# A change to a kernel

A Trainium2 kernel in raw Bass. Each change is traced through the code before it is run; then its result is given, and at the end why.

## The inputs

From the reference program:

~~~python
D_MODEL = 1024
BATCH = 1
SEQ = 256
DEPTH = 2
CHUNK = 64
PLE_DIM = 256
EPS = 1e-6
N_EVEN = (DEPTH + 1) // 2
N_ODD = DEPTH // 2
MIX_WIDTH = D_MODEL
A_HEADS = 8
A_HEAD_DIM = MIX_WIDTH // 2 // A_HEADS
A_WIDTH = A_HEADS * A_HEAD_DIM
GMLP_BLOCK = 128
B_WIDTH = MIX_WIDTH - A_WIDTH
CONV_W = 3
AB_IN = 2 * A_WIDTH + 3 * B_WIDTH
C_HEAD_DIM = 128
C_HEADS = D_MODEL // C_HEAD_DIM
C_WIDTH = C_HEADS * C_HEAD_DIM
D_FF = ((8 * D_MODEL // 3 + 127) // 128) * 128
N_EXPERTS = 8
TOP_K = 2
E_FF = 7 * D_MODEL // 2
kernel_name = "hybrid_gmlp_shortconv_hgrn2_moe_trunk"
_drawn_inputs = setup_inputs
def setup_inputs(seed: int = 0) -> dict:
    key = jax.random.key(seed)
    ks = iter(jax.random.split(key, 32))
    f32 = jnp.float32
    def nrm(shape, scale):
        return jax.random.normal(next(ks), shape, f32) * scale
    return {
        "x": nrm((BATCH, SEQ, D_MODEL), 1.0),
        "p": nrm((DEPTH, BATCH, SEQ, PLE_DIM), 1.0),
        "norm_g": 1.0 + nrm((DEPTH, 4, D_MODEL), 0.1),
        "w_in_ab": nrm((N_EVEN, D_MODEL, AB_IN), D_MODEL ** -0.5),
        "a_ln_g": 1.0 + nrm((N_EVEN, A_WIDTH), 0.1),
        "a_ln_b": nrm((N_EVEN, A_WIDTH), 0.1),
        "a_ws": nrm((N_EVEN, A_HEADS, GMLP_BLOCK, GMLP_BLOCK), GMLP_BLOCK ** -0.5),
        "a_bs": 1.0 + nrm((N_EVEN, A_HEADS, GMLP_BLOCK), 0.1),
        "b_conv": nrm((N_EVEN, CONV_W, B_WIDTH), CONV_W ** -0.5),
        "w_out_ab": nrm((N_EVEN, MIX_WIDTH, D_MODEL), MIX_WIDTH ** -0.5),
        "ffn_w_gu": nrm((N_EVEN, D_MODEL, 2 * D_FF), D_MODEL ** -0.5),
        "ffn_w_down": nrm((N_EVEN, D_FF, D_MODEL), D_FF ** -0.5),
        "w_in_c": nrm((N_ODD, D_MODEL, 4 * C_WIDTH), D_MODEL ** -0.5),
        "lb_param": nrm((DEPTH, C_WIDTH), 0.5),
        "c_onorm_g": 1.0 + nrm((N_ODD, C_WIDTH), 0.1),
        "w_out_c": nrm((N_ODD, C_WIDTH, D_MODEL), C_WIDTH ** -0.5),
        "w_router": nrm((N_ODD, D_MODEL, N_EXPERTS), D_MODEL ** -0.5),
        "b_router": nrm((N_ODD, N_EXPERTS), 0.01),
        "e_w_gu": nrm((N_ODD, N_EXPERTS, D_MODEL, 2 * E_FF), D_MODEL ** -0.5),
        "e_w_down": nrm((N_ODD, N_EXPERTS, E_FF, D_MODEL), E_FF ** -0.5),
        "ple_w_proj": nrm((DEPTH, PLE_DIM, D_MODEL), PLE_DIM ** -0.5),
        "ple_w_gate": nrm((DEPTH, D_MODEL, D_MODEL), D_MODEL ** -0.5),
    }
def setup_inputs(seed=0):
    import zlib
    import numpy as np
    out = dict(_drawn_inputs(seed))
    spreads = {}
    factors = {}
    for name, (base, spread) in spreads.items():
        noise = np.random.default_rng([zlib.crc32(name.encode()), seed]).standard_normal(out[name].shape)
        drawn = base * np.exp(spread * noise) if base else spread * noise
        out[name] = __import__('jax').numpy.asarray(drawn.astype(out[name].dtype))
    for name, factor in factors.items():
        out[name] = (out[name] * factor).astype(out[name].dtype)
    return out
~~~

## The kernel

This version passes the check below. Parts that the changes do not touch are left out, as marked.

~~~python
from contextlib import ExitStack
import concourse.bass as bass
from concourse import mybir
ALU = mybir.AluOpType
ACT = mybir.ActivationFunctionType
AXX = mybir.AxisListType.X
F32 = mybir.dt.float32
F32R = mybir.dt.float32r
BF16 = mybir.dt.bfloat16
I32 = mybir.dt.int32
U8 = mybir.dt.uint8
P = 128
# ... lines 13 to 19 left out
def trunk(nc, x_d, pT_d, columns_d, norm_g, w_in_ab, a_ln_g, a_ln_b, wsT_d, w_out_ab, ffn_w_gu,
# ... lines 21 to 45 left out
    with ExitStack() as ctx:
# ... lines 47 to 63 left out
        before = sb("before", [P, P], BF16)
# ... lines 65 to 846 left out
            hold(6, 0)
            for t in range(T):
                for j in range(4):
                    if t == 0 and j == 2:
                        turn_x(4, 1, True)
                    seg(G_MOE + 1 + j, OUT_FINAL + j // 2, j % 2, t, j % 2 == 0, j % 2 == 1, 5 * T, j % 2 == 1,
                        last_item * EU + EU)
        @block.scalar
        def _(act):
            def hi(g, turns=0):
                for s in range(2):
                    part = slice(s * HW, (s + 1) * HW)
                    if g >= RING:
                        act.wait_ge(used, turns * 2 * RING + (2 * (g - RING) + s + 1))
                    act.wait_ge(raw_full[raw_slot(g)][s], raw_count(g, turns))
                    act.activation(w_hi[:, g % RING, part], raw_part(g, s), ACT.Copy).then_inc(hi_done, 1)
            def product(g, turns=0):
                act.wait_ge(used, turns * 2 * RING + 2 * g)
            def his(a, b):
                for g in range(a, b):
                    hi(g)
            def xT_half(t, n, v, b, final=False):
                act.wait_ge(xT_psum, 2 * T * n + 2 * t + b + 1)
                if v is None:
                    act.activation(xT_hi[:, HK * b:HK * (b + 1), t * P:(t + 1) * P],
                                   PS[:, tile_bank(t, final) + b, :].rearrange("p (k c) -> p k c", k=HK),
                                   ACT.Copy).then_inc(xT_act, 1)
                    return
                for j in range(HK):
                    kt, src = HK * b + j, PS[:, tile_bank(t, final) + b, j * P:(j + 1) * P]
                    m = act.activation(xT_hi[:, kt, t * P:(t + 1) * P], src, ACT.Copy,
                                       scale=vcol[:, v + kt:v + kt + 1])
                m.then_inc(xT_act, 1)
            def xT(t, n, v, final=False):
                for b in range(2):
                    xT_half(t, n, v, b, final)
            def square_y(t, c, src):
                act.activation(junk[:, t * D + c * N:t * D + (c + 1) * N], src, ACT.Square, scale=ROOT,
                               accum_out=ss[:, 2 * c + t:2 * c + t + 1]).then_inc(y_squared, 1)
            def square_psum(t, c):
                square_y(t, c, PS[:, 4 + 2 * t + c, :])
            def square_x(t):
                act.activation(junk[:, t * D:(t + 1) * D], x[:, t, :], ACT.Square, scale=ROOT,
                               accum_out=ss[:, 4 + t:5 + t]).then_inc(ss_ready, 1)
            def square_half(t, c):
                act.wait_ge(x_ready, x_count(3, t, c))
                act.activation(junk[:, t * D + c * N:t * D + (c + 1) * N], x[:, t, c * N:(c + 1) * N], ACT.Square, scale=ROOT,
                               accum_out=ss[:, 2 * c + t:2 * c + t + 1]).then_inc(ss_ready, 1)
            def by_tile(dst, src, func, n, signal):
                act.wait_ge(rstd_ready, T * n + T)
                for t in range(T):
                    m = act.activation(dst[:, t, :], src[:, t, :], func, scale=rstd(n, t))
                m.then_inc(signal, 1)
            act.dma_start(vcol[:, 0:V_ON], columns_d).then_inc(columns_full, 16)
            act.wait_ge(consts, 1)
            act.activation(sg[:, 0:1], ones[:, 0:1], ACT.Copy)
            act.wait_ge(columns_full, 16)
            xT_half(0, 0, V_N00, 0)
            hi(0)
            xT_half(0, 0, V_N00, 1)
            his(1, 3)
            xT(1, 0, V_N00)
            hi(3)
            for t in range(T):
                square_x(t)
            act.wait_ge(router_full, 32)
            for k in range(KT):
                m = act.activation(wr[:, k, :], wr[:, k, :], ACT.Copy, scale=vcol[:, V_N12 + k:V_N12 + k + 1])
            m.then_inc(wr_scaled, 1)
            act.wait_ge(exp_ask, 1)
            act.activation(lbc[:, 0:2, :], lbc[:, 2:4, :], ACT.Exp).then_inc(exp_done, 1)
            his(4, 7)
            product(G_AB + 2)
            by_tile(av, PS[:, 0:2, :], ACT.Gelu_apprx_tanh, 0, v_gelu)
            his(7, 9)
            product(G_AB + 4)
            by_tile(xb, PS[:, 2:4, :], ACT.Copy, 0, xb_ready)
            his(9, 12)
            product(G_AB + 8)
            by_tile(bg, PS[:, 6:8, :], ACT.Copy, 0, bg_ready)
            act.wait_ge(cT_psum, 1)
            act.activation(cT[:, :, 2:SEQ + 2], PS[:, 2:4, :].rearrange("p b (k s) -> p (b k) s", k=2),
                           ACT.Copy).then_inc(cT_ready, 1)
            his(12, 14)
            product(G_AB + 9)
            act.wait_ge(ybT_ready, 1)
            act.activation(xT_hi[:, HK:KT, :], ybT, ACT.Copy).then_inc(yb_act, 1)
            product(G_AB + 10)
            by_tile(uu, PS[:, 0:2, :], ACT.Gelu_apprx_tanh, 0, u_ready)
            act.wait_ge(yT_psum, 1)
            act.activation(xT_hi[:, 0:HK, :], PS[:, 0:2, :].rearrange("p b (k s) -> p (b k) s", k=2),
                           ACT.Copy).then_inc(ya_act, 1)
            his(14, 17)
            for c in range(2):
                act.wait_ge(y_half, Y_OUT + c + 1)
                square_psum(0, c)
            hi(17)
            xT(0, 1, V_N02)
            for c in range(2):
                product(G_OUT + 3 + c)
                square_psum(1, c)
            square_x(0)
            his(18, 20)
            xT(1, 1, V_N02)
            square_x(1)
            def silu(b):
                for t in range(T):
                    m = act.activation(sg[:, t * 256:(t + 1) * 256], PS[:, 2 * (b % 2) + t, 0:256], ACT.Silu,
                                       scale=rstd(1, t))
                m.then_inc(silu_done, 1)
            def hT(n, b):
                act.wait_ge(hT_psum, n)
                act.activation(hT_hi[:, :], PS[:, b, :], ACT.Copy).then_inc(hT_act, 1)
            product(G_FFN + 2)
            act.wait_ge(rstd_ready, 2 * T)
            silu(0)
            hi(20)
            hT(1, 0)
            hi(21)
            product(G_FFN + 4)
            silu(1)
            hi(22)
            hT(2, 2)
            hi(23)
            his(24, 26)
            product(G_FFN + 7)
            silu(2)
            hi(26)
            hT(3, 0)
            def ffn_block(j, it):
                hi(27 + 3 * j, it)
                hi(28 + 3 * j, it)
                product(G_FFN + 10 + 3 * j, it)
                silu(3 + j)
                hi(29 + 3 * j, it)
            with act.Fori(0, PAIRS) as it:
                for j in range(2):
                    ffn_block(j, it)
                    hT(2 * it + (j + 4), 2 * ((3 + j) % 2))
            ffn_block(0, PAIRS)
            hT(FB - 1, 2)
            ffn_block(1, PAIRS)
            act.wait_ge(hT_psum, FB)
            act.activation(hT_last[0], PS[:, 0, :].rearrange("p (k c) -> p k c", k=HK), ACT.Copy).then_inc(hT_act, 1)
            def pT(n):
                act.wait_ge(p_full, 16 * n)
                act.activation(pT_split[n - 1][0], pT_in.rearrange("p (k c) -> p k c", c=P), ACT.Copy).then_inc(pT_act, 1)
            def gate(t, c, final=False):
                act.activation(embeds[1 if final else 0][:, t, c, :], PS[:, tile_bank(t, final) + c, :], ACT.Sigmoid).then_inc(gate_act, 1)
            product(G_PLE0 - 2)
            pT(1)
            for c in range(2):
                act.wait_ge(y_half, Y_FFN + c + 1)
                square_psum(0, c)
            act.wait_ge(y_half, Y_FFN + 3)
            square_psum(1, 0)
            product(G_PLE0)
            square_psum(1, 1)
            xT(0, 2, None)
            his(51, 52)
            product(G_PLE0 + 1)
            xT(1, 2, None)
            his(52, 54)
            for t in range(T):
                if t:
                    his(54, 56)
                for c in range(2):
                    if t == 0:
                        act.wait_ge(y_half, Y_PLE0 + c + 1)
                    else:
                        product(G_PLE0 + 3 + 2 * c)
                    gate(t, c)
# ... lines 1019 to 1021 left out
            his(56, 59)
            product(G_INC + 2)
            by_tile(f_nat[:, :, 0:N], PS[:, 0:2, :], ACT.Copy, 2, f_evac)
            his(59, 61)
            product(G_INC + 4)
            by_tile(f_nat[:, :, N:D], PS[:, 2:4, :], ACT.Copy, 2, f_evac)
            his(61, 62)
# ... lines 1029 to 1034 left out
            his(62, 65)
            product(G_INC + 8)
            by_tile(q_nat[:, :, N:D], PS[:, 2:4, :], ACT.Copy, 2, q_evac)
            hi(65)
# ... lines 1039 to 1042 left out
            hi(66)
            product(G_INC + 10)
            by_tile(iv[:, :, 0:N], PS[:, 0:2, :], ACT.Copy, 2, i_evac)
            hi(67)
# ... lines 1047 to 1056 left out
            his(68, 70)
# ... lines 1058 to 1070 left out
            hi(70)
# ... lines 1072 to 1076 left out
            for t in range(T):
# ... lines 1078 to 1082 left out
                if t == 0:
                    hi(71)
                    act.wait_ge(onorm_full, 16)
                    xT(0, 4, V_ON)
            his(72, 74)
# ... lines 1088 to 1100 left out
            hi(74)
# ... lines 1102 to 1109 left out
            hi(75)
            scale_x(1)
            hi(76)
# ... lines 1113 to 1131 left out
            hi(77)
# ... lines 1133 to 1135 left out
            def item(i, last, first=False):
                product(G_MOE + 2, i * EU)
                unit_silu()
                hi(G_MOE + 7, i * EU)
                if first:
                    hi(G_MOE + 8)
                output(G_MOE + 4, i * EU)
                if first:
                    hi(G_MOE + 9)
                hT(i * EU + (FB + 1), 2)
                if not first:
                    hi(G_MOE + 8, i * EU)
                    hi(G_MOE + 9, i * EU)
# ... lines 1149 to 1152 left out
                def unit(u, end):
                    for q in (10, 11, 12):
                        hi(G_MOE + q, i * EU + u)
# ... lines 1156 to 1162 left out
                    hi(G_MOE + 13, i * EU + u)
                    hi(G_MOE + 14, i * EU + u)
                    hT(i * EU + u + (FB + 2), 2)
                    hi(G_MOE + 15, i * EU + u)
# ... lines 1167 to 1174 left out
                if not last:
                    for q in (4, 5, 6):
                        hi(G_MOE + ITEM + q, i * EU)
            hi(G_MOE + 6)
# ... lines 1179 to 1197 left out
            hi(G_MOE + 4, ended)
# ... lines 1199 to 1211 left out
        def _(dve):
# ... lines 1213 to 1221 left out
            def lo_half(g, s, turns=0):
                part = slice(s * HW, (s + 1) * HW)
                dve.wait_ge(hi_done, turns * 2 * RING + (2 * g + s + 1))
                dve.tensor_tensor(w_lo[:, g % RING, part], raw_part(g, s), w_hi[:, g % RING, part].bitcast(F32),
                                  ALU.subtract).then_inc(lo_done, 1)
            def lo(g, turns=0):
                for s in range(2):
                    lo_half(g, s, turns)
            def los(a, b):
                for g in range(a, b):
                    lo(g)
# ... lines 1233 to 1279 left out
                    dve.scalar_tensor_tensor(out=xc, in0=yx[:, t, c, :] if stage == 4 else yg[t][:, c, :], scalar=y_rstd(t), in1=xc,
                                             op0=ALU.mult, op1=ALU.add).then_inc(x_ready, 1)
            def xT_half(t, n, v, b, final=False):
                dve.wait_ge(xT_act, 2 * T * (5 if final else n) + 2 * t + b + 1)
                if v is None:
                    part = (slice(None), slice(HK * b, HK * (b + 1)), slice(t * P, (t + 1) * P))
                    dve.tensor_tensor(xT_lo[part], PS[:, tile_bank(t, final) + b, :].rearrange("p (k c) -> p k c", k=HK),
                                      xT_hi[part].bitcast(F32), ALU.subtract).then_inc(xT_ready, 1)
                    return
                for j in range(HK):
                    kt, src = HK * b + j, PS[:, tile_bank(t, final) + b, j * P:(j + 1) * P]
                    dst, up = xT_lo[:, kt, t * P:(t + 1) * P], xT_hi[:, kt, t * P:(t + 1) * P].bitcast(F32)
                    m = dve.scalar_tensor_tensor(out=dst, in0=src, scalar=vcol[:, v + kt:v + kt + 1],
                                                 in1=up, op0=ALU.mult, op1=ALU.subtract)
                m.then_inc(xT_ready, 1)
            def xT(t, n, v, final=False):
                for b in range(2):
                    xT_half(t, n, v, b, final)
            dve.memset(cT[:, :, 0:2], 0.0)
            dve.wait_ge(columns_full, 16)
            xT_half(0, 0, V_N00, 0)
            lo(0)
            xT_half(0, 0, V_N00, 1)
            los(1, 3)
            xT(1, 0, V_N00)
            lo(3)
            norm_x(0, 0)
            norm_x(0, 1)
            l0, l1 = vcol[:, V_LB0:V_LB0 + 8], vcol[:, V_LB1:V_LB1 + 8]
            step(dve.tensor_tensor(lbc[:, 0, :], l0, l1, ALU.max))
            step(dve.tensor_tensor(lbc[:, 2, :], l0, lbc[:, 0, :], ALU.subtract))
            step(dve.tensor_tensor(lbc[:, 3, :], l1, lbc[:, 0, :], ALU.subtract))
            dve.sem_inc(exp_ask, 1)
            dve.wait_ge(seg_in, 2)
            ii, ir, cmp = iota_c[:, :].bitcast(I32), rt[:, 0:P].bitcast(I32), rt[:, P:2 * P]
            xr_ = rt[:, 2 * P:3 * P].bitcast(I32)
            step(dve.tensor_copy(marks[:, 0:1], ir[:, 0:1]))
            for k in range(3):
                emit(dve.tensor_scalar(marks[:, k + 1:k + 2], marks[:, 0:1], (-float(ROWS), float(P - ROWS), float(ROWS))[k],
                                       None, ALU.add))
            step(dve.tensor_tensor(xr_, ii, ir, ALU.bitwise_xor))
            step(dve.tensor_tensor(cmp, ii, ir, ALU.is_gt))
            step(dve.tensor_copy(rt[:, 0:P], xr_))
            step(dve.tensor_tensor(cmp, cmp, rt[:, 0:P], ALU.mult))
            for lv in range(7):
                dve.tensor_scalar(seg[:, lv, :], cmp, float(2 ** lv), None, ALU.is_ge)
            step(dve.tensor_copy(rt[:, 0:P], ii))
            step(dve.tensor_copy(iota_c[:, :], rt[:, 0:P]))
            dve.wait_ge(exp_done, 1)
            step(dve.tensor_tensor(lbc[:, 2, :], lbc[:, 0, :], lbc[:, 1, :], ALU.add))
            step(dve.reciprocal(lbc[:, 3, :], lbc[:, 2, :]))
            step(dve.tensor_tensor(lbc[:, 0, :], lbc[:, 0, :], lbc[:, 3, :], ALU.mult))
            step(dve.tensor_tensor(lbc[:, 1, :], lbc[:, 1, :], lbc[:, 3, :], ALU.mult))
            step(dve.tensor_tensor(lbc[:, 2, :], lbc[:, 0, :], lbc[:, 1, :], ALU.add))
            step(dve.tensor_tensor(lbc[:, 0, :], lbc[:, 2, :], lbc[:, 0, :], ALU.subtract))
            step(dve.tensor_scalar(lbc[:, 1, :], lbc[:, 0, :], -1.0, 1.0, ALU.mult, ALU.add))
            los(4, 8)
            dve.wait_ge(ws_full, 16)
            dve.memset(wsT[64:P, :, 0:64], 0.0).then_inc(s_wsE, 1)
            heads = "p t (h d) -> p (t h) d"
            AG = T * AH
            m1, m2 = rt[:, 0:AG], rt[:, AG:2 * AG]
            dve.wait_ge(v_gelu, 1)
            vh, ch, qh = av.rearrange(heads, h=AH), vc.rearrange(heads, h=AH), sq.rearrange(heads, h=AH)
            step(dve.tensor_reduce(m1, vh, AXX, ALU.add))
            step(dve.tensor_scalar(m1, m1, 1.0 / AD, None, ALU.mult))
            step(dve.tensor_tensor(ch, vh, m1.unsqueeze(2).broadcast_to([P, AG, AD]), ALU.subtract))
            lo(8)
            dve.wait_ge(xb_ready, 1)
            dve.wait_ge(used, 2 * (G_AB + 6))
            for t in range(T):
                m = dve.scalar_tensor_tensor(out=xb[:, t, :], in0=PS[:, 4 + t, :], scalar=rstd(0, t), in1=xb[:, t, :],
                                             op0=ALU.mult, op1=ALU.mult)
            m.then_inc(c_ready, 1)
            step(dve.tensor_tensor(qh, ch, ch, ALU.mult))
            step(dve.tensor_reduce(m2, qh, AXX, ALU.add))
            step(dve.tensor_scalar(nr[:, 0, 0:AG], m2, 1.0 / AD, EPS, ALU.mult, ALU.add))
            rsqrt(0, AG)
            lo(9)
            step(dve.tensor_tensor(ch, ch, nr[:, 1, 0:AG].unsqueeze(2).broadcast_to([P, AG, AD]), ALU.mult))
# ... lines 1360 to 1366 stand in the diff
                for k in range(HK):
                    w = vcol[:, V_CONV + tap * HK + k:V_CONV + tap * HK + k + 1]
                    src = cT[:, k, tap:tap + SEQ]
                    if tap == 0:
                        m = dve.tensor_scalar(conv[:, k, :], src, w, None, ALU.mult)
                    else:
                        m = dve.scalar_tensor_tensor(out=conv[:, k, :], in0=src, scalar=w, in1=conv[:, k, :],
                                                     op0=ALU.mult, op1=ALU.add)
                step(m)
# ... lines 1376 to 1384 stand in the diff
                src = PS[:, 2 + h // 4, (h % 4) * P:(h % 4 + 1) * P].rearrange("p (t d) -> p t d", t=T)
                cols = slice(h * AD, (h + 1) * AD)
# ... lines 1387 to 1393 stand in the diff
            los(14, 17)
            for c in range(2):
                dve.wait_ge(y_half, Y_OUT + c + 1)
                weigh_psum(0, c, 1)
            stats_y(0, 0)
            add_y(0, 0)
            lo(17)
            xT(0, 1, V_N02)
            for c in range(2):
                dve.wait_ge(used, 2 * (G_OUT + 3 + c))
                weigh_psum(1, c, 1)
            stats_y(0, 1)
            add_y(0, 1)
            norm_x(1, 0)
            lo(18)
            xT(1, 1, V_N02)
            norm_x(1, 1)
            lo(19)
            def hidden(n, b):
                dve.wait_ge(silu_done, n)
                for t in range(T):
                    cols = slice(t * 256, (t + 1) * 256)
                    m = dve.scalar_tensor_tensor(out=hh[:, cols], in0=PS[:, 2 * (b % 2) + t, 256:512], scalar=rstd(1, t),
                                                 in1=sg[:, cols], op0=ALU.mult, op1=ALU.mult)
                m.then_inc(h_ready, 1)
            def hT(n, b):
                dve.wait_ge(hT_act, n)
                dve.tensor_tensor(hT_lo[:, :], PS[:, b, :], hT_hi[:, :].bitcast(F32), ALU.subtract).then_inc(hT_ready, 1)
            hidden(1, 0)
            lo(20)
            hT(1, 0)
            lo(21)
            hidden(2, 1)
            lo(22)
            hT(2, 2)
            los(23, 26)
            hidden(3, 2)
            lo(26)
            hT(3, 0)
            def ffn_block(j, it):
                lo(27 + 3 * j, it)
                lo(28 + 3 * j, it)
                hidden(2 * it + (j + 4), 3 + j)
                lo(29 + 3 * j, it)
            with dve.Fori(0, PAIRS) as it:
                for j in range(2):
                    ffn_block(j, it)
                    hT(2 * it + (j + 4), 2 * ((3 + j) % 2))
            ffn_block(0, PAIRS)
            hT(FB - 1, 2)
            ffn_block(1, PAIRS)
            dve.wait_ge(hT_act, FB)
            dve.tensor_tensor(hT_last[1], PS[:, 0, :].rearrange("p (k c) -> p k c", k=HK), hT_last[0].bitcast(F32),
                              ALU.subtract).then_inc(hT_ready, 1)
            def pT(n):
                dve.wait_ge(pT_act, n)
                up, low = pT_split[n - 1]
                dve.tensor_tensor(low, pT_in.rearrange("p (k c) -> p k c", c=P), up.bitcast(F32),
                                  ALU.subtract).then_inc(pT_ready, 1)
            def embed_half(n, t, c):
                g, xc = embeds[n][:, t, c, :], x[:, t, c * N:(c + 1) * N]
                dve.wait_ge(gate_act, 2 * T * n + 2 * t + c + 1)
                step(dve.tensor_tensor(g, g, PS[:, embed_banks[n][2 * c + t], :], ALU.mult))
                dve.tensor_tensor(xc, xc, g, ALU.add).then_inc(x_ready, 1)
            def embed(n, t):
                for c in range(2):
                    embed_half(n, t, c)
            pT(1)
            for c in range(2):
                dve.wait_ge(y_half, Y_FFN + c + 1)
                weigh_psum(0, c, 2)
            stats_y(1, 0)
            add_y(1, 0)
            dve.wait_ge(y_half, Y_FFN + 3)
            weigh_psum(1, 0, 2)
            dve.wait_ge(used, 2 * G_PLE0)
            weigh_psum(1, 1, 2)
            xT(0, 2, None)
            stats_y(1, 1)
            add_y(1, 1)
            los(51, 52)
            xT(1, 2, None)
# ... lines 1476 to 1483 stand in the diff
            for hd in range(HEADS):
                dve.wait_ge(fT_act, hd // 2 + 1)
                m = dve.tensor_scalar(fT[:, hd, :], fT[:, hd, :], lbc[:, 1, hd:hd + 1], lbc[:, 0, hd:hd + 1],
                                      ALU.mult, ALU.add)
            step(m)
            step(dve.tensor_scalar(kT, fT, -1.0, 1.0, ALU.mult, ALU.add))
            los(62, 64)
            totals, length = [fT.rearrange("p h s -> p (h s)")], HEADS * SEQ // 2
            for place in [junk[:, :].bitcast(F32)] + [tot[:, 1024 - (1024 >> k):1024 - (512 >> k)] for k in range(5)]:
                pairs = totals[-1].rearrange("p (m e) -> p m e", e=2)
                totals.append(place[:, 0:length])
                step(dve.tensor_tensor(totals[-1], pairs[:, :, 0], pairs[:, :, 1], ALU.mult))
                length //= 2
            los(64, 66)
            dve.wait_ge(qT_act, 4)
            dve.sem_inc(qk_ready, 1)
            lo(66)
            def meet(lv):
                at = attn.rearrange("p h t n -> p (h t) n")
                w, b = 2 ** (lv - 1), level_bank(lv)
                odd = "p g (m e w) -> p g m e w"
                src = PS[:, b:b + 2, :].rearrange("p b (g m w) -> p (b g) m w", g=HEADS, w=w)
                mask = seg[:, lv - 1, :].unsqueeze(1).rearrange(odd, e=2, w=w)[:, :, :, 1, :]
                step(dve.copy_predicated(at.rearrange(odd, e=2, w=w)[:, :, :, 1, :],
                                         mask.broadcast_to([P, 2 * HEADS, P // 2 // w, w]), src))
            def meet_diagonal(half):
                at = attn[:, 4 * half:4 * half + 4].rearrange("p h t n -> p (h t) n")
                src = PS[:, 4 + 2 * half:6 + 2 * half, :].rearrange("p b (g n) -> p (b g) n", g=4)
                step(dve.tensor_tensor(at, src, ident[:, :].unsqueeze(1).broadcast_to([P, HEADS, P]), ALU.mult))
            flat = "p h s -> p (h s)"
            qf, kf = qT.rearrange(flat), kT.rearrange(flat)
            dve.wait_ge(at_done, 1)
            meet_diagonal(1)
            step(dve.tensor_tensor(qT, qT, fT, ALU.mult))
            dve.sem_inc(qk_ready, 1)
            meet_diagonal(0)
            for lv in range(1, 8):
                width, blocks = 2 ** (lv - 1), HEADS * SEQ // 2 ** (lv - 1)
                dve.wait_ge(at_done, lv + 1)
                pv = totals[lv - 1].rearrange("p (m e) -> p m e", e=2)
                q4 = qf.rearrange("p (m e w) -> p m e w", e=2, w=width)
                k4 = kf.rearrange("p (m e w) -> p m e w", e=2, w=width)
                shape = [P, blocks // 2, width]
                dve.tensor_tensor(q4[:, :, 1, :], q4[:, :, 1, :], pv[:, :, 0].unsqueeze(2).broadcast_to(shape), ALU.mult)
                step(dve.tensor_tensor(k4[:, :, 0, :], k4[:, :, 0, :], pv[:, :, 1].unsqueeze(2).broadcast_to(shape),
                                       ALU.mult))
                dve.sem_inc(qk_ready, 1)
                if lv < 5:
                    meet(lv)
                if lv == 4:
                    dve.sem_inc(met, 1)
                if lv == 6:
                    lo(67)
            los(68, 70)
            def norm_o(t):
                dve.wait_ge(o_sq, t + 1)
                heads = slice(t * HEADS, (t + 1) * HEADS)
                ot = oo[:, t, :].rearrange("p (h n) -> p h n", n=HD)
                step(dve.tensor_reduce(rt[:, heads], osq[t].rearrange("p (g n) -> p g n", n=HD), AXX,
                                       ALU.add))
                step(dve.tensor_scalar(nr[:, 0, heads], rt[:, heads], 1.0 / HD, EPS, ALU.mult, ALU.add))
                rsqrt(t * HEADS, (t + 1) * HEADS)
                step(dve.tensor_tensor(ot, PS[:, o_bank(t):o_bank(t) + 2, :].rearrange("p b (h n) -> p (b h) n", n=HD),
                                       nr[:, 1, heads].unsqueeze(2).broadcast_to([P, HEADS, HD]), ALU.mult))
            def gate_o(t):
                dve.wait_ge(g_evac, 2 + t)
                dve.tensor_tensor(oo[:, t, :], oo[:, t, :], gg[:, t, :], ALU.mult).then_inc(o_ready, 1)
                dve.wait_ge(o_ready, t + 1)
            dve.wait_ge(at_done, 9)
            step(dve.tensor_copy(attx, PS[:, 6:8, :].rearrange("p b (h n) -> p (b h) n", h=4)))
            dve.sem_inc(attn_ready, 1)
            norm_o(0)
            lo(70)
            gate_o(0)
            lo(71)
            dve.wait_ge(onorm_full, 16)
            xT(0, 4, V_ON)
            norm_o(1)
            gate_o(1)
            lo(72)
            xT(1, 4, V_ON)
            lo(73)
# ... lines 1566 to 1632 left out
            lo_half(74, 0)
# ... lines 1634 to 1640 left out
            lo_half(74, 1)
# ... lines 1642 to 1665 left out
            lo(75)
            lo(76)
# ... lines 1668 to 1723 left out
            def item(i, last, first=False):
                lo(G_MOE + 7, i * EU)
                if first:
                    los(G_MOE + 8, G_MOE + 10)
                hT(i * EU + (FB + 1), 2)
                if not first:
                    lo(G_MOE + 8, i * EU)
# ... lines 1731 to 1733 left out
                if not first:
                    lo(G_MOE + 9, i * EU)
                def unit(u, end):
                    for q in (10, 11, 12):
                        lo(G_MOE + q, i * EU + u)
# ... lines 1739 to 1746 left out
                    lo(G_MOE + 13, i * EU + u)
                    lo(G_MOE + 14, i * EU + u)
                    hT(i * EU + u + (FB + 2), 2)
                    lo(G_MOE + 15, i * EU + u)
# ... lines 1751 to 1759 left out
                if not last:
                    for q in (4, 5, 6):
                        lo(G_MOE + ITEM + q, i * EU)
                    unit_hidden(i * EU + EU + (FB + 1))
            los(G_MOE + 5, G_MOE + 7)
# ... lines 1765 to 1797 left out
            lo(G_MOE + 4, last_item * EU + EU)
# ... lines 1799 to 1843 left out
~~~

## The check

Each version is built for the chip and then run in the instruction-level simulator with its race detector on. The run must end, and the outputs must be finite and agree with the reference within bounds. A version can fail by a data race, a semaphore race, a deadlock, NaN or inf, wrong values, a read of memory that it has not written, or a refusal by the build. The simulator fills memory that was never written with NaN and refuses most reads of bytes that still belong to an earlier tile.

## Change 1, to the kernel above

~~~diff
--- before.py
+++ after.py
@@ -1360,7 +1360,6 @@
             dve.wait_ge(ln_full, 32)
             step(dve.tensor_tensor(vc, vc, lng.unsqueeze(1).broadcast_to([P, T, AW]), ALU.mult))
             dve.tensor_tensor(vc, vc, lnb.unsqueeze(1).broadcast_to([P, T, AW]), ALU.add).then_inc(vn_ready, 1)
-            lo(10)
             dve.wait_ge(cT_ready, 1)
             dve.wait_ge(vn_ready, 1)
             for tap in range(3):
@@ -1376,9 +1375,11 @@
             dve.wait_ge(bgT_psum, 1)
             step(dve.tensor_tensor(ybT, conv, PS[:, 4:6, :].rearrange("p b (k s) -> p (b k) s", k=2), ALU.mult))
             dve.sem_inc(ybT_ready, 1)
+            lo_half(10, 0)
             dve.wait_ge(yb_act, 1)
             dve.tensor_tensor(xT_lo[:, HK:KT, :], ybT, xT_hi[:, HK:KT, :].bitcast(F32), ALU.subtract).then_inc(yb_ready, 1)
-            los(11, 13)
+            lo_half(10, 1)
+            lo(11)
             dve.wait_ge(u_ready, 1)
             dve.wait_ge(gm_done, 1)
             for h in range(AH):
@@ -1387,7 +1388,7 @@
                 m = dve.scalar_tensor_tensor(out=ya[:, :, cols], in0=src, scalar=vcol[:, V_ABS + h:V_ABS + h + 1],
                                              in1=uu[:, :, cols], op0=ALU.add, op1=ALU.mult)
             m.then_inc(ya_ready, 1)
-            lo(13)
+            los(12, 14)
             dve.wait_ge(ya_act, 1)
             dve.tensor_tensor(xT_lo[:, 0:HK, :], PS[:, 0:2, :].rearrange("p b (k s) -> p (b k) s", k=2),
                               xT_hi[:, 0:HK, :].bitcast(F32), ALU.subtract).then_inc(yaT_ready, 1)
@@ -1476,8 +1477,10 @@
             los(52, 54)
             for t in range(T):
                 if t:
-                    los(54, 56)
+                    lo(54)
                 embed(0, t)
+                if t:
+                    lo(55)
                 xT(t, 3, V_N10)
                 norm_x(2, t)
             los(56, 62)
~~~

### Trace

1. The hunks, in order.
- Hunk 1 drops `lo(10)` before the `cT_ready` wait. It touches `w_lo` slot 10 % RING, raw segment 10 and `lo_done`.
- Hunk 2 puts `lo_half(10, 0)` after the `ybT_ready` increment and `lo_half(10, 1)` after the `yb_ready` subtraction, and `los(11, 13)` becomes `lo(11)`.
- Hunk 3 turns `lo(13)` into `los(12, 14)` after `ya_ready`.
- Hunk 4 splits `los(54, 56)`, with `lo(54)` before `embed(0, 1)` and `lo(55)` after it.

2. Are counts and operands kept? The `lo_half` order is still 10/0, 10/1, 11, 12, 13 and 54, 55, so every value of `lo_done` keeps its meaning. Each half waits `hi_done >= 2*g+s+1`, which is 21 and 22 for segment 10. No operand is new. `w_lo` slots are guarded through `hi`, which waits `used` first. No race arises here.

3. Ring sizes. The loop over `PAIRS` runs segments 27 to 32 each trip, six segments or 12 halves, and `hi_done` advances by `turns * 2 * RING`. So 2*RING = 12 and RING = 6. Check: `hi(13)` waits `used >= 2*7+2 = 16`, which is what `product(G_AB + 8)` already waited for if G_AB = 0.

4. How deep is the raw ring? The definition of `raw_slot` and the load loop are left out. `raw_slot(g)` takes no turn argument, so a plain modulo ring must repeat after six segments: depth 1, 2, 3 or 6. In the passing code ACT runs `his(12, 14)` before `yb_act`, and DVE runs `los(11, 13)` only after `yb_act`. So `hi(13)` may depend at most on `lo(10)`, and depth is at least 3. That leaves 3 or 6.

5. Would 6 fit? A segment is 512 by 512 fp32 (2560 columns by K = 1024 in 10 segments), 8 KiB per partition. `w_hi` and `w_lo` take 96 KiB. Six raw segments take 48 KiB, making 144 KiB. `x`, `xT_hi` and `xT_lo` add 24, for 168 KiB; `junk` adds 4, for 172 KiB. `fT`, `kT`, `qT`, `iv` and `attn` are 8 KiB each, 40 more, for 212 KiB, above the roughly 208 KiB usable that the Trainium skill's page on SBUF gives. Some aliasing is unseen, so this is strong but not exact. Depth 3 saves 24 KiB and fits.

6. Depth 3 at the moved code. Raw segment 13 shares its slot with segment 10. The load into half s must follow both readers, `hi(10)` and `lo_half(10, s)`, since `lo_half` reads `raw_part(10, s)`. What does ACT need? `hi(13)` half 1 waits `raw_full` for segment 13, half 1, so it needs `lo_half(10, 1)`.

7. Run the two queues. DVE reaches `ybT_ready`, does `lo_half(10, 0)` (`lo_done` 21), then stops at `dve.wait_ge(yb_act, 1)`. ACT, after `cT_ready`, runs `his(12, 14)`: segment 12 needs raw 9, already freed by `lo(9)`; 13/0 needs `lo_done` 21, present; 13/1 needs 22. The only increment to 22 is `lo_half(10, 1)`, behind the `yb_act` wait. `yb_act` is incremented by the `xT_hi[:, HK:KT, :]` copy, which follows `his(12, 14)` on ACT. The cycle is ACT hi(13)/1, raw load 13/1, DVE lo 10/1, `yb_act`, ACT. In the old order `lo(10)` preceded every wait in that cycle.

8. Does hunk 3 add another cycle? Y_OUT finishes c = 0 at segment 12 and c = 1 at 13 (`used` waits at G_OUT+3+c), so 12 and 13 are the later products. `ya_ready` leads to `yT_psum` and `ya_act`, both ahead of `his(14, 17)` on ACT, and `lo(12)` waits only for `hi(12)`. PE lines are left out, but no printed line makes a cycle.

9. Hunk 4. ACT runs `his(54, 56)` before `gate(1, c)`; DVE waits `gate_act` in `embed(0, 1)` before `lo(55)`. At depth 3 `hi(55)` needs raw 52, freed by `los(52, 54)`. The second gate waits for segments through 51 only, and segment 55 belongs to the next projection. This closes.

10. Weighing: the cycle of step 7 holds on every schedule if the raw ring has three slots, as divisibility, the lower bound and space all indicate. The remaining doubt is the unseen `raw_slot`, which might give early segments extra room. The forecast is a hang at the first layer's output projection, before any output is written.

Verdict before the run: it deadlocks (chance of passing: 14 in 100).

### Result

The version deadlocked.

~~~text
DeadlockException: Deadlock detected!
simulate(): machine quiescent with 10 timeline(s) still parked — deadlock:
  Core 0: DVE waits for ACT, ACT waits for SP, SP waits for DVE.
  The program has branches, so an instruction said to be still to come may never run.
  Core 0: DVE is stuck at I-7009 (TensorTensor, kernel.py:1380): yb_act (Sem156) is 0 and must be >= 1. ACT I-5428 (Activation, kernel.py:933) would add 1, but comes 2 instructions after I-5425, where ACT is stuck.
  Core 0: ACT is stuck at I-5425 (Activation, kernel.py:862): raw_full1b (Sem106) is 64 and must be >= 80. SP I-104 (DMACopy, kernel.py:222) would add 16, but SP is stuck at it; 18 more instructions would add to it.
  Core 0: SP is stuck at I-104 (DMACopy, kernel.py:222): lo_done (Sem116) is 21 and must be >= 22. DVE I-7011 (TensorTensor, kernel.py:1225) would add 1, but comes 1 instruction after I-7009, where DVE is stuck; 216 more instructions would add to it.
  Core 0: PL is stuck at I-1171 (DMACopy, kernel.py:331): gain_free (Sem120) is 0 and must be >= 1. DVE I-7098 (EventSemaphore, just before kernel.py:1275) would add 1, but comes 53 instructions after I-7009, where DVE is stuck; 2 more instructions would add t
~~~

## Trying a fix

Step 7 found it: ACT waits `raw_full1b` at 64 for 80, the fifth load of a three-slot ring; SP waits `lo_done` at 21 for 22; DVE holds `lo_half(10, 1)` behind `yb_act`, 0 of 1. A repair must issue that half before the wait, still after `ybT_ready`.

~~~diff
--- before.py
+++ after.py
@@ -1376,8 +1376,7 @@
             step(dve.tensor_tensor(ybT, conv, PS[:, 4:6, :].rearrange("p b (k s) -> p (b k) s", k=2), ALU.mult))
             dve.sem_inc(ybT_ready, 1)
-            lo_half(10, 0)
+            lo(10)
             dve.wait_ge(yb_act, 1)
             dve.tensor_tensor(xT_lo[:, HK:KT, :], ybT, xT_hi[:, HK:KT, :].bitcast(F32), ALU.subtract).then_inc(yb_ready, 1)
-            lo_half(10, 1)
             lo(11)
             dve.wait_ge(u_ready, 1)
~~~

With both halves ahead of `yb_act`, `lo_done` reaches 22, SP loads 13/1, and ACT passes `his(12, 14)`. Segment 10 already has its `hi_done` 22 from `his(9, 12)`, and the order and total of increments stay unchanged. The remaining risk is PE's left-out order: it may need segment 12 before `yT_psum` or `gm_done`, or segment 55 before the second gate. The printed counts make both unlikely. Chance of passing: 88 in 100.

The patched version passed the check.

The run confirms that `lo(10)` ahead of the wait cures the hang; the patched version was not run on a chip. It gives up the split of segment 10. The cause's "must issue that half before the wait" is too strong: ACT's `hi(13)` could instead move behind its `yb_act` copy. "Fifth load of a three-slot ring" should read fifth load of slot 1. The forecast's worry about PE guessed at left-out lines; hunks 3 and 4 were not tested alone.

## Why change 1 failed

Each queue issues in program order, so a wait holds back everything behind it. The change left `lo_half(10, 1)` behind DVE's wait for `yb_act`. ACT signals `yb_act` only after `hi(13)`, whose second half waits for a load that SP holds back until `lo_half(10, 1)` has run. Before the change, `lo(10)` stood ahead of the `cT_ready` wait, so DVE freed both halves of the slot before it reached the wait for `yb_act`. The Trainium skill's page on debugging hangs names unsatisfiable semaphore waits as a hang cause, so a chip would hang too (not run).

The trace in hindsight. The verdict was right, by the real cause. Step 7 decided it. Steps 3 and 9 hold on recounting: the second half of `hi(13)` waits for `used` 16, equal to 2·8 of `product(G_AB + 8)`, and the second gate waits for 2·52 = 104, segments through 51. Step 5 was an estimate of space, since aliasing and some dtypes are left out; the 80 in the message settles depth 3, as six slots would ask for 48. Step 8 leaned on left-out PE lines. The patched version keeps segments 12 and 13 after `ya_ready` and the split of 54 and 55, so the doubts about both close in the simulator.

To carry over. When a read that frees a ring slot moves behind a wait, check, half by half, whether the signal for that wait depends, directly or through other queues, on the load that will refill this slot.
